# A change to a kernel

A Trainium2 kernel in raw Bass. Each change is traced through the code before it is run; then its result is given, and at the end why.

## The inputs

From the reference program:

~~~python
D_MODEL = 1024
BATCH = 1
SEQ = 256
DEPTH = 1
N_MIXERS = 2
ATT_HEADS = 8
ATT_HEAD_DIM = D_MODEL // ATT_HEADS
MOBA_BLOCK = 256
MOBA_TOPK = 3
MOBA_QUERY_CHUNK = 32
MLSTM_HEADS = 8
MLSTM_DV = D_MODEL // MLSTM_HEADS
MLSTM_DQK = MLSTM_DV // 2
MLSTM_CHUNK = 64
GATE_SOFTCAP = 15.0
D_FF = 4 * D_MODEL
RMS_EPS = 1e-6
N_ATTN_LAYERS = (DEPTH + N_MIXERS - 1) // N_MIXERS
N_MLSTM_LAYERS = DEPTH // N_MIXERS
DEPTH_2 = 2
CHUNK = 64
Q_BLOCK = 128
HEAD_DIM = 64
CONV_WIDTH = D_MODEL // 2
LRU_WIDTH = D_MODEL // 2
CONV_GROUPS = CONV_WIDTH // HEAD_DIM
LRU_HEADS = LRU_WIDTH // HEAD_DIM
SHORT_CONV_K = 3
LRU_CONV_K = 4
RG_C = 8.0
SB_HEADS = D_MODEL // HEAD_DIM
D_FF_2 = ((8 * D_MODEL // 3 + 255) // 256) * 256
N_MOD = 6
EPS = 1e-6
_drawn_inputs = setup_inputs
def setup_inputs(seed=0):
    out = dict(first_inputs(seed))
    for name, value in second_inputs(seed + 1).items():
        if name != "x":
            out[name + "_2"] = value
    return out
def setup_inputs(seed=0):
    import zlib
    import numpy as np
    out = dict(_drawn_inputs(seed))
    spreads = {}
    factors = {'l0_ada_b_2': 2.716,
     'l0_mix_norm_2': 8.0,
     'l0_conv_b_b_2': 64.0,
     'l0_rg_a_w_2': 3.487,
     'l0_rg_a_b_2': 64.0,
     'l0_rg_x_b_2': 64.0,
     'l0_ffn_norm_2': 64.0,
     'l1_ada_b_2': 4.141,
     'l1_mix_norm_2': 64.0,
     'l1_q_norm_2': 64.0,
     'l1_k_norm_2': 64.0,
     'l1_ffn_norm_2': 64.0,
     'l1_w_qkv_2': 2.669,
     'l1_w_out_2': 2.672}
    for name, (base, spread) in spreads.items():
        noise = np.random.default_rng([zlib.crc32(name.encode()), seed]).standard_normal(out[name].shape)
        drawn = base * np.exp(spread * noise) if base else spread * noise
        out[name] = __import__('jax').numpy.asarray(drawn.astype(out[name].dtype))
    for name, factor in factors.items():
        out[name] = (out[name] * factor).astype(out[name].dtype)
    return out
~~~

## The kernel

This version passes the check below. Parts that the changes do not touch are left out, as marked.

~~~python
from contextlib import ExitStack
import concourse.bass as bass
from concourse import mybir
F32 = mybir.dt.float32
F32R = mybir.dt.float32r
ALU = mybir.AluOpType
ACT = mybir.ActivationFunctionType
AX = mybir.AxisListType
P = 128
TOK = 256
NT = TOK // P
D = 1024
KB = D // P
CH = 512
# ... lines 15 to 66 left out
def block_program(nc, a, out):
    ctx = ExitStack()
    with ctx:
# ... lines 70 to 73 left out
        def sem(name):
            return ctx.enter_context(nc.semaphore(name))
# ... lines 76 to 87 left out
        gain = sb("gain", [P, 4, D])
# ... lines 89 to 91 left out
        ones = sb("ones", [P, P])
# ... lines 93 to 98 left out
        sums = sb("sums", [P, 2])
# ... lines 100 to 130 left out
        stick_keep, stick_left, stick_new = (gain[:, n, 0:2 * SC] for n in range(3))
# ... lines 132 to 135 left out
        xr = lru_buf(ada_raw[:, 2, 1024:2048])
        gate_r = lru_buf(scratch[:, 7168:8192])
        gate_i = lru_buf(scratch[:, 8192:9216])
        lru_b = lru_buf(scratch[:, 9216:10240])
        lru_a = lru_buf(xn_flat[:, 0:1024])
        lru_h = lru_buf(xn_flat[:, 1024:2048])
        hbuf = scratch[:, 0:1024].rearrange("p (b n) -> p b n", n=TOK)
        gbuf = scratch[:, 1024:2048].rearrange("p (b n) -> p b n", n=TOK)
        squares = scratch[:, 0:2048].rearrange("p (t n) -> p t n", t=NT)
        htok = scratch[:, 0:1024].rearrange("p (t n) -> p t n", t=NT)
        gtok = scratch[:, 1024:2048].rearrange("p (t n) -> p t n", t=NT)
        sg_h, sg_gate, sg_silu, sg_up = (scratch[:, n * CH:(n + 1) * CH].rearrange("p (b n) -> p b n", n=TOK)
                                         for n in range(4))
        acc = ps("acc", [P, 4, CH])
        ub = ps("ub", [P, 2, CH])
        tp = ps("tp", [P, 2, CH])
        o_bank = [acc[:, b, :] for b in range(4)] + [ub[:, 0, :], ub[:, 1, :], tp[:, 0, :], tp[:, 1, :]]
        def acc_tile(t):
            return acc[:, 2 * t:2 * t + 2, :].rearrange("p b n -> p (b n)")
        def hT_blocks(j):
            return slice(2 * (j % 2), 2 * (j % 2) + 2)
        last_h = aT_hi[:, 0:4, :], aT_lo[:, 0:4, :]
        def chunk_banks(ct):
            c = ct - T0["qkv2"]
            return tp[:, :, :] if c < 0 else acc[:, 2 * (c % 2):2 * (c % 2) + 2, :]
        def pair_out(p):
            bank = acc[:, p // 2, :] if p < 4 else ub[:, p // 2 - 2, :]
            return bank[:, (p % 2) * TOK:(p % 2 + 1) * TOK]
        def out_pairs(n):
            b = slice(2 * n, 2 * n + 2)
            if n < 2:
                return acc[:, n, :].rearrange("p (b n) -> p b n", n=TOK), hT_hi[:, b, :], hT_lo[:, b, :]
            return ub[:, n - 2, :].rearrange("p (b n) -> p b n", n=TOK), aT_hi[:, b, :], aT_lo[:, b, :]
        def sum_bank(m):
            if m in (18, 19):
                return acc[:, 2 + m % 2, :]
            if m < 8:
                return (tp[:, 1, :] if m < 4 else acc[:, 1, :], ub[:, 0, :], ub[:, 1, :], acc[:, 2, :])[m % 4]
            return (tp if m < 12 else ub)[:, m % 2, :]
        def flat(h):
            return h.rearrange("p b n -> p (b n)")
        apart = {2 * u + 1: tuple(flat(part) for part in pair) for u, pair in (
            (U_WO1 + 2, (hT_hi[:, :, :], hT_lo[:, :, :])),
            (U_WIN - 2, (aT_hi[:, 4:KB, :], aT_lo[:, 4:KB, :])),
            (U_WOUT0 + 2, (aT_hi[:, 4:KB, :], aT_lo[:, 4:KB, :])),
            (U_QKV2 - 1, (aT_hi[:, 4:KB, :], aT_lo[:, 4:KB, :])),
            (U_WOUT1 + 2, (aT_hi[:, 0:4, :], aT_lo[:, 0:4, :])))}
        before_in_slot = {v + SLOTS: v - SLOTS for v in apart}
        before_in_slot.update({2 * U_QKV2 + 1: 2 * U_QKV2 - 5, 2 * U_QKV2 + 3: 2 * U_QKV2 - 3})
        def slot_of(v):
            return (v + 2 * (v % 2) * (v > 2 * U_QKV2)) % SLOTS
        def rounded_part(v):
            return apart[v][0] if v in apart else w_hi[:, slot_of(v), :]
        def rest_part(v):
            return apart[v][1] if v in apart else w_lo[:, slot_of(v), :]
        hT_sums = flat(hT_hi[:, :, :]), flat(hT_lo[:, :, :])
        def ada_of(j, t):
            return 3 * (j % 2) + t
        def blocks_in(banks):
            return banks.rearrange("p a (b n) -> p a b n", n=TOK)
        def blocks_of(banks):
            return banks.rearrange("p a (b n) -> p b a n", n=TOK)
        NORMS_T = 3, 5
        def norm_banks(k, t):
            if k in NORMS_T:
                return [acc[:, 2 * t, :], acc[:, 2 * t + 1, :]]
            if k == 1:
                return [acc[:, 0, :], acc[:, 1, :]]
            if k == 2:
                return [tp[:, 0, :], tp[:, 1, :]]
            return [ub[:, 0, :], ub[:, 1, :]] if t else [tp[:, 0, :], tp[:, 1, :]]
        x_loaded = [sem("x_loaded0"), sem("x_loaded1")]
        rows_loaded = sem("rows_loaded")
        small_loaded = sem("small_loaded")
        gain_spread = sem("gain_spread")
        gain_loaded = [sem(f"gain_loaded{n}") for n in range(8)]
        w_loaded = [sem(f"w_loaded{n}") for n in range(SLOTS)]
        hi_done = sem("hi_done")
        lo_done = sem("lo_done")
        w_used = sem("w_used")
        half_done = sem("half_done")
        tile0_first = sem("tile0_first")
        tile0_done = sem("tile0_done")
        tile1_gated = sem("tile1_gated")
        mix_loaded = [sem(f"mix_loaded{n}") for n in range(6)]
        mix_used = sem("mix_used")
        ada_loaded = [sem(f"ada_loaded{n}") for n in range(6)]
        ada_bias = sem("ada_bias")
        ada_used = sem("ada_used")
        ada_sum = sem("ada_sum")
        ada_out = sem("ada_out")
        ada_hi = sem("ada_hi")
        ada_lo = sem("ada_lo")
        ada_gain_done = sem("ada_gain_done")
        consts = sem("consts")
        pool_chain = sem("pool_chain")
        dve_chain = sem("dve_chain")
        act_chain = sem("act_chain")
        cols_T = sem("cols_T")
        cols_done = sem("cols_done")
        lam_exp = sem("lam_exp")
        lam_done = sem("lam_done")
        sq_done = sem("sq_done")
        sq_half = sem("sq_half")
        var_done = sem("var_done")
        x_half = sem("x_half")
        norm_scaled = sem("norm_scaled")
        rstd_done = sem("rstd_done")
        xn_done = sem("xn_done")
        nT_done = sem("nT_done")
        n_hi = sem("n_hi")
        n_lo = sem("n_lo")
        x_ready = sem("x_ready")
        chunk_a = sem("chunk_a")
        chunk_v = sem("chunk_v")
        cT0 = sem("cT0")
        cT1 = sem("cT1")
        cT_a = sem("cT_a")
        cT_v = sem("cT_v")
        v_a = sem("v_a")
        v_v = sem("v_v")
        qk_sq_done = sem("qk_sq_done")
        qk_ss_done = sem("qk_ss_done")
        qk_rstd_done = sem("qk_rstd_done")
        s_ready = sem("s_ready")
        s_max = sem("s_max")
        s_exp = sem("s_exp")
        s_norm = sem("s_norm")
        pT_ready = sem("pT_ready")
        pT_copied = sem("pT_copied")
        o_ready = sem("o_ready")
        o_hi = sem("o_hi")
        o_lo = sem("o_lo")
        new_sticks = sem("new_sticks")
        z_ready = sem("z_ready")
        z_masked = sem("z_masked")
        z_keep = sem("z_keep")
        z_beta = sem("z_beta")
        z_left = sem("z_left")
        z_w = sem("z_w")
        wT_ready = sem("wT_ready")
        wT_copied = sem("wT_copied")
        so_ready = sem("so_ready")
        so_hi = sem("so_hi")
        so_lo = sem("so_lo")
        act_h = sem("act_h")
        h_ready = sem("h_ready")
        g_rest = sem("g_rest")
# ... lines 284 to 319 left out
        gains = [a["norm_mix_pre"][0], a["norm_mix_post"][0], a["norm_ffn_pre"][0], a["norm_ffn_post"][0],
# ... lines 321 to 332 left out
        def _(sp):
# ... lines 334 to 369 left out
            def load_gain(n):
                sp.dma_start(gain[:, n % 4, :], gains[n].partition_broadcast(P)).then_inc(gain_loaded[n], 16)
# ... lines 372 to 393 left out
            for g, name in enumerate(("l0_rg_a_w_2", "l0_rg_x_w_2")):
                for e in range(2):
                    q = slice(LRU_HEAD * e, LRU_HEAD * (e + 1))
# ... lines 397 to 475 left out
            parts = [(t, slice(c * CH, (c + 1) * CH)) for t in range(NT) for c in range(2)]
# ... lines 477 to 481 left out
        def _(pool):
# ... lines 483 to 487 left out
            def start_sums(layer, third, dst=None):
                c = slice(third * UNIT, (third + 1) * UNIT)
# ... lines 490 to 507 left out
            pool.memset(ones[:, :], 1.0).then_inc(consts, 1)
# ... lines 509 to 550 left out
        def _(act):
# ... lines 552 to 555 left out
                act.wait_ge(act_chain, n_chain[0])
            def split_hi(u, i=None, per=0):
                if u >= U_END:
                    return
                for v in range(2 * u, 2 * u + 2):
                    split_part(v, i, per)
            def split_part(v, i=None, per=0):
                act.wait_ge(w_loaded[v % SLOTS], plus(16 * (v // SLOTS + 1), i, 16 * 2 * per // SLOTS))
                if v in before_in_slot:
                    act.wait_ge(w_used, before_in_slot[v] + 1)
                elif v >= SLOTS:
                    act.wait_ge(w_used, plus(v - SLOTS + 1, i, 2 * per))
                act.activation(rounded_part(v), w_raw[:, v % SLOTS, :], ACT.Copy).then_inc(hi_done, 1)
            def splits(u0, u1):
                for u in range(u0, u1):
                    split_hi(u)
            n_sq = [0]
            def row_square(t, src):
                n_sq[0] += 1
                act.activation(squares[:, t, :], src, ACT.Square, accum_out=sums[:, t:t + 1]).then_inc(sq_done, 1)
            def half_rstd(t, h, first):
                n_sq[0] += 1
                act.wait_ge(sq_done, n_sq[0])
                act.wait_ge(var_done, first)
                chained(act.activation(log_var[:, t:t + 1], half_sums[:, 2 * t + h:2 * t + h + 1], ACT.Ln,
                                       bias=var[:, t:t + 1]))
                act.activation(rstd[:, t:t + 1], log_var[:, t:t + 1], ACT.Exp, scale=-0.5).then_inc(rstd_done, 1)
            def half_square(t, h, src, done):
                act.activation(squares[:, t, h * CH:(h + 1) * CH], src, ACT.Square, scale=D ** -0.5,
                               accum_out=half_sums[:, 2 * t + h:2 * t + h + 1]).then_inc(done, 1)
            n_norm = [0]
            def norm(u, layer=None, parts=(0, 0, 0, 0)):
                k = n_norm[0]
                n_norm[0] += 1
                ada_parts(layer, parts[0], parts[1])
                for t in range(NT):
                    act.wait_ge(x_ready, 2 * (k - 1) + t + 1)
                    row_square(t, x[:, t, :])
                    if k == 4 or t == 1:
                        split_part(2 * u + 2 + t)
                    ada_parts(layer, parts[1 + t], parts[2 + t])
                    if t == 0:
                        norm_hi(k, 0)
                    if t == 0 and k in (3, 5):
                        split_part(2 * u + 2)
                norm_hi(k, 1)
            def norm_hi(k, t, groups=(0, 1)):
                for g in groups:
                    act.wait_ge(nT_done, 4 * k + 2 * t + g + 1)
                    act.activation(aT_hi[:, 4 * g:4 * g + 4, t * P:(t + 1) * P],
                                   norm_banks(k, t)[g].rearrange("p (b n) -> p b n", n=P), ACT.Copy).then_inc(n_hi, 1)
            def ada_parts(layer, n0, n1):
                for n in range(n0, n1):
                    c = ADA_ORDER[layer][n]
                    if layer and c == 10:
                        act.wait_ge(x_ready, 8)
                    act.wait_ge(ada_sum, 12 * layer + n + 1)
                    dst = mod[:, c * CH:(c + 1) * CH] if c < 10 else gate_ffn[:, (c - 10) * CH:(c - 9) * CH]
                    act.activation(dst, sum_bank(12 * layer + n), ACT.Copy).then_inc(ada_out, 1)
            def copy_chunk(u, bank, ct):
                act.wait_ge(w_used, parts_to(u + 2))
                if ct >= 2:
                    act.wait_ge(cT1, ct - 1)
                act.activation(tokbuf[:, ct % 2, 0, :], bank, ACT.Copy).then_inc(chunk_a, 1)
            def copy_features(u, bank, dst, b):
                act.wait_ge(w_used, parts_to(u + 2))
                act.activation(dst[:, b:b + 3:2, :], bank.rearrange("p (b n) -> p b n", n=TOK), ACT.Copy).then_inc(cT_a, 1)
            def copy_T(dst, ct, b, scale=1.0):
                act.wait_ge(cT0, ct + 1)
                act.activation(dst[:, b:b + 2, :], chunk_banks(ct)[:, 0, :].rearrange("p (b n) -> p b n", n=TOK),
                               ACT.Copy, scale=scale).then_inc(cT_a, 1)
# ... lines 627 to 633 stand in the diff
                act.wait_ge(consts, 1)
                for t in range(NT):
                    act.wait_ge(x_loaded[t], 16)
                    row_square(t, x[:, t, :])
                    act.wait_ge(sq_done, n_sq[0])
                    chained(act.activation(log_var[:, t:t + 1], sums[:, t:t + 1], ACT.Ln, scale=1.0 / D, bias=eps[:, 0:1]))
# ... lines 640 to 648 stand in the diff
            first_norm(U_QKV1)
            act.activation(ones_r[:, :], ones[:, :], ACT.Copy)
            def rounded(dst, src):
                act.activation(dst[0], src, ACT.Copy).then_inc(ada_hi, 1)
            for step, n in ATT_STEPS:
                if step == "H":
                    split_hi(U_QKV1 + n)
                elif step == "X":
                    act.wait_ge(cols_T, 1)
                    act.activation(cols[:, :, 0:N_ROWS], ub[:, 0, 0:64].rearrange("p (b r) -> p b r", r=16)[:, :, 0:N_ROWS],
                                   ACT.Copy).then_inc(cols_done, 1)
                    act.activation(silu_c[:, :], ub[:, 0, 64:64 + KB], ACT.Silu).then_inc(cols_done, 1)
                    act.wait_ge(cols_done, 1)
                    chained(act.activation(lam[:, 0, :], cols[:, :, R_LAMBDA], ACT.Abs))
                    act.preload_act_table_set("natural_log_exp_and_others")
                    act.activation(lam[:, 1, :], lam[:, 0, :], ACT.Exp, scale=-1.0).then_inc(lam_exp, 1)
                elif step == "E" and n == 0:
                    copy_chunk(U_QKV1, acc[:, 0, :], T0["qkv1"])
                elif step == "E" and n < 4:
                    copy_features(U_QKV1 + 2 * n, acc[:, 2 * (n % 2), :], qkT, 4 * QKV_CHUNKS[n])
                elif step == "E":
                    copy_v(U_QKV1 + 2 * n, n - 4)
                elif step == "T":
                    copy_T(qkT, T0["qkv1"], 4 * QKV_CHUNKS[n])
                elif step == "A":
                    act.wait_ge(s_max, n + 1)
                    r = n % 4
                    for t, lo, w in ((0, 0, P), (1, P, TOK)):
                        act.activation(prob[:, r, lo:lo + w], prob[:, r, lo:lo + w], ACT.Exp, scale=DH ** -0.5,
                                       bias=att_nmax[:, r, t:t + 1], accum_out=att_sum[:, r, t:t + 1]).then_inc(s_exp, 1)
                elif step == "W":
                    act.wait_ge(pT_ready, n + 1)
                    act.activation(probT[:, n, :], tp[:, n % 2, 0:SC], ACT.Copy).then_inc(pT_copied, 1)
                elif step == "V":
                    act.wait_ge(o_ready, n + 1)
                    act.activation(aT_hi[:, n, :], o_bank[n][:, 0:TOK], ACT.Copy).then_inc(o_hi, 1)
            def mlp_norm(u):
                n_norm[0] += 1
                act.wait_ge(tile0_first, 1)
                half_square(0, 0, acc[:, 0, :], sq_half)
                act.wait_ge(tile0_done, 1)
                half_square(0, 1, acc[:, 1, :], sq_done)
                half_rstd(0, 1, 1)
                act.wait_ge(w_used, parts_to(u - 1))
                half_square(1, 0, acc[:, 2, :], sq_half)
                act.wait_ge(x_half, 1)
                half_square(0, 0, x[:, 0, 0:CH], sq_half)
                act.wait_ge(x_ready, 1)
                half_square(0, 1, x[:, 0, CH:D], sq_done)
                half_rstd(0, 1, 3)
                act.wait_ge(post_scaled, 2)
                half_square(1, 1, acc[:, 3, :], sq_done)
                half_rstd(1, 1, 2)
                norm_hi(1, 0)
                split_part(2 * u + 2)
                split_part(2 * u + 3)
                act.wait_ge(x_half, 2)
                half_square(1, 0, x[:, 1, 0:CH], sq_half)
                act.wait_ge(x_ready, 2)
                half_square(1, 1, x[:, 1, CH:D], sq_done)
                half_rstd(1, 1, 4)
                ada_parts(0, 0, 2)
                norm_hi(1, 1)
            mlp_norm(U_MLP)
            def mlp_first(u):
                ada_parts(0, 2, 4)
                split_hi(u + 2)
                act.wait_ge(w_used, parts_to(u + 2))
                act.activation(gtok, tp[:, :, :], ACT.Relu).then_inc(act_h, 1)
                split_hi(u + 3)
                act.wait_ge(h_T, 1)
# ... lines 720 to 752 left out
            def win_norm(u):
# ... lines 754 to 769 left out
                norm_hi(2, 0)
# ... lines 771 to 778 left out
                norm_hi(2, 1)
# ... lines 780 to 936 left out
        def _(dve):
# ... lines 938 to 947 left out
            def split_part(v, i=None, per=0):
                dve.wait_ge(hi_done, hi_count(v, i, per))
                dve.tensor_tensor(rest_part(v), w_raw[:, v % SLOTS, :], rounded_part(v).bitcast(F32),
                                  ALU.subtract).then_inc(lo_done, 1)
# ... lines 952 to 959 left out
            def norm_rows(t, g, shift, out=0):
# ... lines 961 to 963 left out
                for g in range(2):
                    if out:
                        dve.wait_ge(ada_out, out + g + 1)
                    c = slice(g * CH, (g + 1) * CH)
                    dve.scalar_tensor_tensor(xn[:, t, c], src[:, c], rstd[:, t:t + 1], by[:, c], ALU.mult,
                                             op).then_inc(xn_done, 1)
            def norm_lo(t, q):
# ... lines 971 to 973 left out
                part = (slice(None), slice(4 * q, 4 * q + 4), slice(t * P, (t + 1) * P))
                bank_lo(aT_lo[part], aT_hi[part], norm_banks(k, t)[q].rearrange("p (b n) -> p b n", n=P)).then_inc(n_lo, 1)
            half = slice(0, CH), slice(CH, D)
# ... lines 977 to 1045 left out
            def columns(n):
                return slice(0, D) if n is None else slice(n * CH, (n + 1) * CH)
# ... lines 1048 to 1090 left out
                dve.wait_ge(tile0_first, n // 2 + 1)
                gated(0, g_mod, 0)
                if out:
                    split_part(2 * u_end + 1)
                dve.wait_ge(tile0_done, n + 1)
                gated(0, g_mod, 1).then_inc(x_ready, 1)
                dve.wait_ge(x_ready, 2 * n + 1)
                norm_scale(0, g)
                dve.wait_ge(w_used, parts_to(u_end - 1))
                gated(1, g_mod, 0)
                norm_rows(0, g, shift, out)
                if not out:
                    split_part(2 * u_end + 1)
                dve.wait_ge(w_used, parts_to(u_end))
                gated(1, g_mod, 1).then_inc(x_ready, 1)
                norm_lo(0, 0)
                if out:
                    norm_lo(0, 1)
                dve.wait_ge(x_ready, 2 * n + 2)
                if out:
                    norm_scale(1, g)
                else:
                    dve.tensor_tensor(xn[:, 1, 0:CH], x[:, 1, 0:CH], g[:, 0:CH], ALU.mult).then_inc(norm_scaled, 1)
                    norm_lo(0, 1)
                    dve.tensor_tensor(xn[:, 1, CH:D], x[:, 1, CH:D], g[:, CH:D], ALU.mult).then_inc(norm_scaled, 1)
                    dve.wait_ge(norm_scaled, 4)
                norm_rows(1, g, shift)
                split_part(2 * u_end + 2)
                norm_lo(1, 0)
                split_part(2 * u_end + 3)
                norm_lo(1, 1)
            def ada(slot, loads, third, col, before, i=None, per=0, step=0, src=None, dst=None):
                dve.wait_ge(ada_loaded[slot], plus(16 * loads, i, 16 * step))
                if before:
                    dve.wait_ge(ada_used, plus(before, i, per))
                part = mod[:, third * UNIT:(third + 1) * UNIT] if dst is None else dst
                dve.scalar_tensor_tensor(part, ada_slot[slot] if src is None else src, silu_c[:, bass.ds(col, 1)], part,
                                         ALU.mult, ALU.add).then_inc(ada_used, 1)
            def ada_mix(n):
                if n == 0:
                    dve.wait_ge(cols_done, 2)
                    dve.wait_ge(ada_bias, 16 * 3)
                dve.wait_ge(mix_loaded[n % 6], 16 * (n // 6 + 1))
                if n >= 2:
                    dve.wait_ge(mix_used, n - 1)
                part = mod[:, n % 2 * D:(n % 2 + 1) * D]
                dve.scalar_tensor_tensor(part, mix_slot[n % 6], silu_c[:, n // 2:n // 2 + 1], part,
                                         ALU.mult, ALU.add).then_inc(mix_used, 1)
            n_rests = [0]
            def rounded_rest(dst, src):
                n_rests[0] += 1
                dve.wait_ge(ada_hi, n_rests[0])
                dve.tensor_tensor(dst[1], src, dst[0].bitcast(F32), ALU.subtract).then_inc(ada_lo, 1)
            def ada_gain(layer, c, out):
                dve.wait_ge(ada_out, out)
                g = 4 + 2 * layer + (c == 4)
                dve.wait_ge(gain_loaded[g], 16)
                part = mod[:, c * D:(c + 1) * D]
                dve.scalar_tensor_tensor(part, part, 1.0, gain[:, g % 4, :], ALU.add, ALU.mult).then_inc(ada_gain_done, 1)
            def copy_chunk(u, bank, ct):
                dve.wait_ge(w_used, parts_to(u + 2))
                if ct >= 2:
                    dve.wait_ge(cT1, ct - 1)
                dve.tensor_copy(tokbuf[:, ct % 2, 1, :], bank).then_inc(chunk_v, 1)
            def copy_features(u, bank, dst, b):
                dve.wait_ge(w_used, parts_to(u + 2))
                dve.tensor_copy(dst[:, b + 1:b + 4:2, :], bank.rearrange("p (b n) -> p b n", n=TOK)).then_inc(cT_v, 1)
            def copy_T(dst, ct, b, scale=1.0):
                dve.wait_ge(cT1, ct + 1)
                dve.tensor_scalar(dst[:, b + 2:b + 4, :], chunk_banks(ct)[:, 1, :].rearrange("p (b n) -> p b n", n=TOK),
                                  scale, None, ALU.mult).then_inc(cT_v, 1)
            def copy_v(u, n):
                dve.wait_ge(w_used, parts_to(u + 2))
                dve.tensor_copy(vtok[:, 1, n * CH:(n + 1) * CH], acc[:, 2 * n + 1, :]).then_inc(v_v, 1)
            for t in range(NT):
# ... lines 1166 to 1172 stand in the diff
                    split_part(2 * U_QKV1)
                    norm_lo(0, 0)
                    split_part(2 * U_QKV1 + 1)
            norm_lo(0, 1)
            norm_lo(1, 0)
            norm_lo(1, 1)
            def lambda_columns():
                dve.wait_ge(lam_exp, 1)
                e, s, s2, q, m = (lam[:, n, :] for n in (1, 3, 4, 5, 6))
                chained(dve.tensor_scalar(lam[:, 2, :], e, 2.0, None, ALU.add))
                chained(dve.reciprocal(lam[:, 2, :], lam[:, 2, :]))
                chained(dve.tensor_tensor(s, e, lam[:, 2, :], ALU.mult))
                chained(dve.tensor_tensor(s2, s, s, ALU.mult))
                chained(dve.tensor_scalar(q, s2, 1.0 / 19.0, None, ALU.mult))
                for n in range(8, 0, -1):
                    chained(dve.scalar_tensor_tensor(q, q, 1.0 / (2 * n + 1), s2, ALU.add, ALU.mult))
                chained(dve.scalar_tensor_tensor(q, q, 1.0, s, ALU.add, ALU.mult))
                chained(dve.tensor_scalar(m, cols[:, :, R_LAMBDA], -1.0, 0.0, ALU.mult, ALU.max))
                chained(dve.scalar_tensor_tensor(q, q, 2.0, m, ALU.mult, ALU.add))
                chained(dve.tensor_scalar(lam[:, 8, :], q, RG_C, None, ALU.mult))
                dve.tensor_scalar(lam[:, 9, :], q, -RG_C, None, ALU.mult).then_inc(lam_done, 1)
            def att_max_of(h):
                r = h % 4
                dve.wait_ge(s_ready, h + 1)
                if h >= 4:
                    dve.wait_ge(pT_ready, h - 3)
                slope = 2.0 ** (-8.0 * (h + 1) / HEADS)
                chained(dve.scalar_tensor_tensor(prob[:, r, :], neg_dist[:, :], slope * DH ** 0.5, ub[:, h % 2, 0:SC],
                                                 ALU.mult, ALU.add))
                dve.reduce_max(att_max[:, r, 0:1], prob[:, r, 0:P], AX.X)
                chained(dve.reduce_max(att_max[:, r, 1:2], prob[:, r, P:SC], AX.X))
                dve.tensor_scalar(att_nmax[:, r, :], att_max[:, r, :], -DH ** -0.5, None, ALU.mult).then_inc(s_max, 1)
            def att_norm(h):
                r = h % 4
                dve.wait_ge(s_exp, 2 * h + 2)
                chained(dve.reciprocal(att_rsum[:, r, :], att_sum[:, r, :]))
                for t, lo, n in ((0, 0, P), (1, P, TOK)):
                    dve.tensor_scalar(prob[:, r, lo:lo + n], prob[:, r, lo:lo + n], att_rsum[:, r, t:t + 1], None,
                                      ALU.mult).then_inc(s_norm, 1)
            for step, n in ATT_STEPS:
                if step == "L":
                    split_lo(U_QKV1 + n)
                elif step == "J":
                    split_part(2 * U_QKV1 + n)
                elif step == "Y":
                    lambda_columns()
                elif step == "E" and n == 0:
                    copy_chunk(U_QKV1, acc[:, 1, :], T0["qkv1"])
                elif step == "E" and n < 4:
                    copy_features(U_QKV1 + 2 * n, acc[:, 2 * (n % 2) + 1, :], qkT, 4 * QKV_CHUNKS[n])
                elif step == "E":
                    copy_v(U_QKV1 + 2 * n, n - 4)
                elif step == "T":
                    copy_T(qkT, T0["qkv1"], 4 * QKV_CHUNKS[n])
                elif step == "S":
                    if n == 0:
                        dve.wait_ge(consts, 5)
                    att_max_of(n)
                elif step == "A":
                    att_norm(n)
                elif step == "G":
                    ada_mix(n)
                elif step == "V":
                    dve.wait_ge(o_hi, n + 1)
                    bank_lo(aT_lo[:, n, :], aT_hi[:, n, :], o_bank[n][:, 0:TOK]).then_inc(o_lo, 1)
            dve.wait_ge(gain_loaded[1], 16)
            dve.wait_ge(gain_loaded[2], 16)
            dve.wait_ge(mix_used, 16)
            mlp_norm(U_MLP, gain[:, 1, :], gain[:, 2, :])
            def ada_third(j, t, i=None):
                before = 3 * j - 2 + t if j > 1 else max(2 * j + t - 1, 0)
# ... lines 1244 to 1304 left out
            dve.wait_ge(gain_loaded[3], 16)
            dve.wait_ge(ada_gain_done, 1)
            win_norm(U_WIN, gain[:, 3, :], G_M, SH_M)
# ... lines 1308 to 1494 left out
        def _(pe):
            def part_ready(v, i=None, per=0):
                pe.wait_ge(lo_done, plus(v + 1, i, 2 * per))
            def project_tile(v, t, k, outp, op_hi, op_lo, start, stop):
                wh, wl, q = rounded_part(v), rest_part(v), slice(t * P, (t + 1) * P)
                for n in range(2):
                    c = slice(n * CH, (n + 1) * CH)
# ... lines 1502 to 1505 left out
            def project(u, h, bank, i=None, per=0, first=0, operand=None, lo_count=0, parts=(0, 1)):
                op_hi, op_lo = operand or (aT_hi[:, 4 * h:4 * h + 4, :], aT_lo[:, 4 * h:4 * h + 4, :])
                if lo_count:
                    for q in range(2):
                        part_ready(2 * u + q, i, per)
                        for t in range(NT):
                            for k in range(2 * q, 2 * q + 2):
                                c = slice((k % 2) * CH, (k % 2 + 1) * CH)
# ... lines 1514 to 1517 left out
                    for q in range(2):
                        for t in range(NT):
                            for k in range(2 * q, 2 * q + 2):
                                c = slice((k % 2) * CH, (k % 2 + 1) * CH)
# ... lines 1522 to 1531 left out
            def down_block(v, k, t, n, start, stop, lo=True, operand=(hT_hi, hT_lo)):
                wh, wl, q, c = rounded_part(v), rest_part(v), slice(t * P, (t + 1) * P), slice(n * CH, (n + 1) * CH)
# ... lines 1534 to 1600 left out
            def project_T(u, h, banks, i=None, per=0):
                for q in range(2):
                    v = 2 * u + q
                    part_ready(v, i, per)
                    for f in range(2):
                        outp = banks[f][:, h * TOK:(h + 1) * TOK]
                        for k in range(4):
                            c, b = slice(k * HALF + f * P, k * HALF + (f + 1) * P), 4 * q + k
# ... lines 1609 to 1613 left out
            def project_T_wide(u, banks, i=None, per=0):
                for q in range(2):
                    v = 2 * u + q
                    part_ready(v, i, per)
                    for k in range(4):
                        b = 4 * q + k
                        c = [slice(k * HALF + f * P, k * HALF + (f + 1) * P) for f in range(2)]
# ... lines 1621 to 1719 left out
                    products(t, 2, aT_hi, rest_part)
                pe.wait_ge(n_lo, 4)
                products(1, 2, aT_lo, rounded_part).then_inc(w_used, 1)
                pe.wait_ge(hi_done, hi_count(2 * u + 3))
                for t in range(NT):
                    products(t, 3, aT_hi, rounded_part)
                    products(t, 3, aT_lo, rounded_part)
                part_ready(2 * u + 3)
                for t in range(NT):
                    last = products(t, 3, aT_hi, rest_part, end=True)
                last.then_inc(w_used, 1)
            def no_sums():
                return None
            def hidden_T(h, out):
                n = h.shape[-1] // P
                for b in range(n):
                    for t in range(NT):
                        q = (b % 2) * TOK + t * P
                        last = pe.transpose(out[:, b // 2, q:q + P], h[:, t, b * P:(b + 1) * P], ident[:, :])
                last.then_inc(h_T, 1)
            def out_unit(u, order, n, operand=None, lo_count=0, parts=(0, 1)):
                c, h = order[n]
                project(u + n, h, lambda t: acc[:, 2 * t + c, :], first=order[0][1], operand=operand,
                        lo_count=lo_count, parts=parts)
            def out_last(u, order, lo_count=0, sums=()):
                v, h = 2 * u + 4, order[2][1]
                op_hi, op_lo = aT_hi[:, 4 * h:4 * h + 4, :], aT_lo[:, 4 * h:4 * h + 4, :]
                def tile(t, p):
                    return project_tile(v + p, t, 2 * (p % 2), acc[:, 2 * t + p // 2, :], op_hi, op_lo, False, p % 2 == 1)
                if lo_count:
                    for p, t in ((0, 0), (0, 1), (1, 0)):
                        part_ready(v + p)
                        for n in range(2):
                            for w in (rounded_part(v + p), rest_part(v + p)):
                                pe.matmul(acc[:, 2 * t, :], op_hi[:, 2 * p + n, t * P:(t + 1) * P],
                                          w[:, n * CH:(n + 1) * CH], start=False, stop=False)
                    pe.wait_ge(y_lo, lo_count)
                    for p, t in ((0, 0), (0, 1), (1, 0)):
                        for n in range(2):
                            last = pe.matmul(acc[:, 2 * t, :], op_lo[:, 2 * p + n, t * P:(t + 1) * P],
                                             rounded_part(v + p)[:, n * CH:(n + 1) * CH], start=False,
                                             stop=p == 1 and n == 1)
                        if t == 1:
                            last.then_inc(w_used, 1)
                    last.then_inc(tile0_first, 1)
                else:
                    part_ready(v)
                    tile(0, 0)
                    tile(1, 0).then_inc(w_used, 1)
                    part_ready(v + 1)
                    tile(0, 1).then_inc(tile0_first, 1)
                for p in (2, 3):
                    part_ready(v + p)
                    last = tile(0, p)
                last.then_inc(tile0_done, 1)
                if sums:
                    ada_sums(1, *sums)
                for p in (1, 2, 3):
                    tile(1, p).then_inc(w_used, 1)
            def chunk_T(ct, before):
                if before:
                    pe.wait_ge(cT_a, before)
                    pe.wait_ge(cT_v, before)
                par = ct % 2
                for g, done in enumerate((cT0, cT1)):
                    for b in range(2):
                        for t in range(NT):
                            last = pe.transpose(chunk_banks(ct)[:, g, b * TOK + t * P:b * TOK + (t + 1) * P],
                                                tokbuf[:, par, t, (2 * g + b) * P:(2 * g + b + 1) * P], ident[:, :])
                    last.then_inc(done, 1)
            pe.wait_ge(consts, 1)
            def warm_up(n):
                for _ in range(n):
# ... lines 1793 to 1801 stand in the diff
            def scores(h, q, k):
                pe.matmul(ub[:, h % 2, 0:P], q[:, 0:P], k[:, 0:P], start=True, stop=True)
                return pe.matmul(ub[:, h % 2, P:SC], q[:, P:TOK], k[:, :], start=True, stop=True)
            def weights_T(h, w):
                for n in range(3):
                    last = pe.transpose(tp[:, h % 2, n * P:(n + 1) * P], w[:, n * P:(n + 1) * P], ident[:, :])
                return last
            def weighted(o, wT, v0, v1):
                pe.matmul(o[:, 0:P], v0, wT[:, 0:P], start=True, stop=True)
                pe.matmul(o[:, P:TOK], v0, wT[:, P:2 * P], start=True, stop=False)
                return pe.matmul(o[:, P:TOK], v1, wT[:, 2 * P:SC], start=False, stop=True)
            weights = chunks = 0
            for step, n in ATT_STEPS:
                if step == "U" and 1 < n < 12:
                    c = n // 2
                    if c >= 2 and n % 2 == 0:
                        pe.wait_ge(cT_a, C0["qkv1"] + c - 1)
                        pe.wait_ge(cT_v, C0["qkv1"] + c - 1)
                    if 1 <= c < 4:
                        project_T(U_QKV1 + n, n % 2, [acc[:, 2 * (c % 2) + p, :] for p in range(2)])
                    else:
                        project(U_QKV1 + n, n % 2, lambda t: acc[:, 2 * (c % 2) + t, :])
                elif step == "U" and n >= 12:
                    pe.wait_ge(o_lo, 8 if n >= 14 else 4)
                    if n < 14:
                        out_unit(U_WO1, OUT_LO_FIRST, n - 12)
                    elif n == 14:
                        out_last(U_WO1, OUT_LO_FIRST)
                elif step == "X":
                    pe.wait_ge(rows_loaded, 16 * 7)
                    for b in range(LB):
                        pe.transpose(ub[:, 0, 16 * b:16 * b + N_ROWS], rows[:, b * P:(b + 1) * P], ident[0:N_ROWS, 0:N_ROWS])
                    pe.transpose(ub[:, 0, 64:64 + KB], c_rows[:, :], ident[0:KB, 0:KB]).then_inc(cols_T, 1)
                elif step == "T":
                    pe.wait_ge(chunk_a, T0["qkv1"] + 1)
                    pe.wait_ge(chunk_v, T0["qkv1"] + 1)
                    chunk_T(T0["qkv1"], C0["qkv1"])
                    chunks = n + 1
                elif step == "S":
                    if n == 0:
                        pe.wait_ge(cols_done, 2)
                    pe.wait_ge(cT_a, C0["qkv1"] + (4 if n >= HEADS // 2 else 2))
                    pe.wait_ge(cT_v, C0["qkv1"] + (4 if n >= HEADS // 2 else 2))
                    if n >= 2:
                        pe.wait_ge(s_max, n - 1)
                    scores(n, qkT[:, n, :], qkT[:, HEADS + n, :]).then_inc(s_ready, 1)
                elif step == "W":
                    pe.wait_ge(s_norm, 2 * n + 2)
                    pe.wait_ge(cT_a, C0["qkv1"] + chunks)
                    pe.wait_ge(cT_v, C0["qkv1"] + chunks)
                    if n >= 2:
                        pe.wait_ge(pT_copied, n - 1)
                    weights_T(n, prob[:, n % 4, :]).then_inc(pT_ready, 1)
                    weights = n + 1
                elif step == "V":
                    pe.wait_ge(v_a, 2)
                    pe.wait_ge(v_v, 2)
                    pe.wait_ge(pT_copied, HEADS if n >= 6 else n + 1)
                    if n >= 4:
                        pe.wait_ge(s_max, HEADS)
                    f = slice(n * DH, (n + 1) * DH)
                    weighted(o_bank[n][:, 0:TOK], probT[:, n, :], vtok[:, 0, f], vtok[:, 1, f]).then_inc(o_ready, 1)
            ub_banks = ub[:, 0, :], ub[:, 1, :]
            tp_banks = tp[:, 0, :], tp[:, 1, :]
            def rounded_sums(m, halves, n, of=(0, 1)):
                pe.wait_ge(ada_lo, n)
                for i in of:
                    hi, lo = (part[i] for part in halves)
                    out = sum_bank(m + i) if len(hi.shape) == 2 else blocks_of_bank(sum_bank(m + i), hi.shape[-1])
                    pe.matmul(out, ones_r[:, :], hi, start=True, stop=False)
                    pe.matmul(out, ones_r[:, :], lo, start=False, stop=True).then_inc(ada_sum, 1)
            def blocks_of_bank(bank, n):
# ... lines 1874 to 1876 left out
            def ada_sums(layer, n0, n1):
                for n in range(n0, n1):
# ... lines 1879 to 1882 left out
                    pe.matmul(sum_bank(m), ones[:, :], of[:, c * CH:(c + 1) * CH], start=True,
# ... lines 1884 to 1999 left out
            def pair_scores(p):
                for q, k, lo in ((slice(0, P), slice(0, P), 0), (slice(P, TOK), slice(0, TOK), P)):
                    for e in range(2):
                        f = slice(SB_DH * e, SB_DH * (e + 1))
                        last = pe.matmul(ub[:, e, lo:lo + k.stop], qkT[f, p, q], qkT[f, KB + p, k], start=True, stop=True)
                return last
            def pair_weighted(p):
                out = pair_out(p)
                for v, q, w in ((0, slice(0, TOK), slice(0, TOK)), (1, slice(P, TOK), slice(TOK, SC))):
                    for e in range(2):
                        f = slice(SB_DH * e, SB_DH * (e + 1))
# ... lines 2011 to 2013 left out
            for step, n in STICK_STEPS:
# ... lines 2015 to 2041 left out
                elif step == "W":
# ... lines 2043 to 2045 left out
                    for e in range(2):
                        for b in range(3):
                            q = slice(e * SC + b * P, e * SC + (b + 1) * P)
# ... lines 2049 to 2079 left out
~~~

## The check

Each version is built for the chip and then run in the instruction-level simulator with its race detector on. The run must end, and the outputs must be finite and agree with the reference within bounds. A version can fail by a data race, a semaphore race, a deadlock, NaN or inf, wrong values, a read of memory that it has not written, or a refusal by the build. The simulator fills memory that was never written with NaN and refuses most reads of bytes that still belong to an earlier tile.

## Change 1, to the kernel above

~~~diff
--- before.py
+++ after.py
@@ -627,7 +627,7 @@
             def copy_v(u, n):
                 act.wait_ge(w_used, parts_to(u + 2))
                 act.activation(vtok[:, 0, n * CH:(n + 1) * CH], acc[:, 2 * n, :], ACT.Copy).then_inc(v_a, 1)
-            act.dma_start(gain[0:P:P // 2, 0, 0:CH], gains[0].rearrange("(a n) -> a n", a=2)).then_inc(gain_loaded[0], 16)
+            act.dma_start(gain[0:P:P // 4, 0, 0:TOK], gains[0].rearrange("(a n) -> a n", a=4)).then_inc(gain_loaded[0], 16)
             def first_norm(u):
                 n_norm[0] += 1
                 act.preload_act_table_set("natural_log_exp_and_others")
@@ -640,9 +640,8 @@
                     act.activation(rstd[:, t:t + 1], log_var[:, t:t + 1], ACT.Exp, scale=-0.5).then_inc(rstd_done, 1)
                     if t == 0:
                         split_part(2 * u)
-                        norm_hi(0, 0, (0,))
                         split_part(2 * u + 1)
-                norm_hi(0, 0, (1,))
+                        norm_hi(0, 0)
                 split_part(2 * u + 2)
                 norm_hi(0, 1)
                 split_part(2 * u + 3)
@@ -1166,7 +1165,7 @@
                 n_rstd[0] += 1
                 dve.wait_ge(rstd_done, n_rstd[0])
                 for c in range(2):
-                    dve.wait_ge(gain_spread, c + 1)
+                    dve.wait_ge(gain_spread, 4)
                     dve.scalar_tensor_tensor(xn[:, t, c * CH:(c + 1) * CH], x[:, t, c * CH:(c + 1) * CH], rstd[:, t:t + 1],
                                              acc[:, 2 + c, :], ALU.mult, ALU.mult).then_inc(xn_done, 1)
                 if t == 0:
@@ -1793,9 +1792,10 @@
                     pe.matmul(ub[:, 0, :], ones[:, :], ones[:, :].unsqueeze(1).broadcast_to([P, 4, P]), start=True, stop=True)
             warm_up(3)
             pe.wait_ge(gain_loaded[0], 16)
-            for n in range(2):
-                q = slice(n * P // 2, n * P // 2 + 1)
-                pe.matmul(acc[:, 2 + n, :], ones[q, :], gain[q, 0, 0:CH], start=True, stop=True).then_inc(gain_spread, 1)
+            for n in (0, 2, 1, 3):
+                q = slice(n * P // 4, n * P // 4 + 1)
+                pe.matmul(acc[:, 2 + n // 2, n % 2 * TOK:(n % 2 + 1) * TOK], ones[q, :], gain[q, 0, 0:TOK], start=True,
+                          stop=True, tile_position=(n * P // 4, 0)).then_inc(gain_spread, 1)
             warm_up(1)
             pe.wait_ge(consts, 2)
             first_entry(U_QKV1, (acc[:, 0, :], acc[:, 1, :]))
~~~

### Trace

1. Hunks in order.
 - ACT `dma_start`: the first gain row goes to partitions 0, 32, 64, 96 of `gain[:, 0, 0:256]` in four pieces, instead of partitions 0 and 64 in two. It still increments `gain_loaded[0]` by 16.
 - ACT `first_norm`: both groups of `norm_hi(0, 0)` now follow `split_part(2 * u + 1)` inside the t == 0 trip. Semaphores touched: `nT_done`, `n_hi`, `hi_done`.
 - DVE first norm: the waits on `gain_spread` change from 1 and 2 to 4 and 4.
 - PE: four K=1 matmuls in the order 0, 2, 1, 3, 256 columns each, with `tile_position=(32n, 0)`. They write `acc` banks 2 and 3 and increment `gain_spread` four times.

2. DMA shapes. The destination `gain[0:P:P // 4, 0, 0:TOK]` has 128/32 = 4 rows of 256. The source of 1024 values, rearranged with a=4, is [4, 256], so partition 32n gets gain columns 256n to 256n+255. The partition step is in dim 0, where it belongs for a DMA. Four rows give k = 4, and the issuing sequencer supplies the other 12 increments. `pe.wait_ge(gain_loaded[0], 16)` therefore still means that all data has landed. Shape and completion agree.

3. Does each matmul read written bytes? `q` is 0:1, 32:33, 64:65, 96:97. `gain[q, 0, 0:TOK]` is exactly a written row. `ones[q, :]` comes from the Pool memset over all partitions, which `pe.wait_ge(consts, 1)` covers. No row outside the four is read.

4. Output placement:
 - n=0: bank 2, columns 0:256, gain 0:256.
 - n=2: bank 3, columns 0:256, gain 512:768.
 - n=1: bank 2, columns 256:512, gain 256:512.
 - n=3: bank 3, columns 256:512, gain 768:1024.

 DVE reads `acc[:, 2 + c, :]` for gain columns 512c to 512c+511, which matches. Multiplying by 1.0 over one row broadcasts it over 128 output partitions.

5. Could the second `start=True` in a bank spoil the first half? n=1 clears the written bits over bank 2 in all four quadrants, including those set by n=0. It clears bits, not data. n=0 is a complete group with `stop=True`, and nothing accumulates on it later. The values of n=0 survive.

6. Operand rules. The row position must equal the operand start partition, one of 0/32/64/96. It is 0, 64, 32, 96 for both `ones[q]` and `gain[q]`. The column position is 0 and the output starts at PSUM partition 0 with 128 columns of the array. Each output is 1024 bytes inside a 2048-byte bank. Nothing here breaks a stated operand rule.

7. ACT order, t = 0. The old order was split 2u, n_hi group 0, split 2u+1, the t = 1 statistics, then n_hi group 1. Now ACT waits for `nT_done` 1 and 2 before the t = 1 statistics. Can that close a cycle? `split_part(2 * u)` and `split_part(2 * u + 1)` are the first parts and need their weight loads. DVE needs `rstd_done` 1 and `gain_spread` 4, then produces both halves of `xn[:, 0, :]` before its own `split_part(2 * U_QKV1)`, so both t = 0 transpose groups have their input without any t = 1 result. DVE's later `norm_lo(0, 0)` needs an n_hi increment that follows. The body of `first_entry` is left out, but the `nT_done` count 4k + 2t + g + 1 puts (0,0) and (0,1) before (1,0). The printed lines show no cycle.

8. DVE wait of 4. The increments number exactly 4, all before `first_entry`. PE matmuls complete in program order, so a count of 4 covers both banks. With c = 0 DVE now waits longer than before, which costs time only. Any other wait on `gain_spread`, such as before `load_gain(4)` refills `gain[:, 0, :]`, would be in left-out SP lines and is not judged.

9. How do the four matmuls stand to each other on PE? They occupy row tiles 0, 64, 32 and 96, so they are different row tiles of the array. The Trainium skill's tensor-engine page says that matmuls in distinct row groups run concurrently, with starts about 4 ns apart. 256 columns stream for over 100 ns even warm. n=0 is thus still streaming into bank 2 when n=1, two instructions later, begins writing bank 2. The same holds for n=2 and n=3 in bank 3. Does the 0, 2, 1, 3 order separate them? It puts one instruction between two writers of a bank, and that instruction sits in another row tile and does not delay the next. In-order completion does not prevent overlap.

10. Is that overlap forbidden? The Trainium skill's PSUM page says that two TensorE writes from different row tiles of one tiling mode into one bank and quadrant collide: an error at four or more fp32 columns, and software must synchronise them. Here there are 256 columns and all four quadrants. The only waits before the group are `consts` and `gain_loaded[0]`, and there is none between the members. The `.then_inc(gain_spread, 1)` on each is waited on by DVE, not by PE between n=0 and n=1.

11. Compare the removed code: row tile 0 wrote bank 2 and row tile 64 wrote bank 3, one bank per row tile. `pair_scores` likewise writes `ub[:, e, ...]`, with e also choosing the 64-row tile. The change drops this separation for the gain row.

12. Neighbours. `warm_up` writes `ub` bank 0 with all rows, so it shares no bank with the four. `first_entry` receives banks 0 and 1 of `acc`. DVE reads banks 2 and 3 only after the count of 4. No further conflict shows.

13. Weighing. Data layout, values, counts and the ACT reorder all hold on the printed lines. The one fault found is the unordered pair n=0/n=1 in bank 2, with its twin n=2/n=3 in bank 3. It arises at the start of the kernel, before any other doubtful place. It would be reported as a PSUM bank conflict. The uncertainty is whether the simulator's detector treats row tiles of one engine as concurrent; if it takes PE order as sufficient, the version passes. The forecast is a data race.

Verdict before the run: it fails with a data race (chance of passing: 42 in 100).

### Result

The version failed with a data race.

~~~text
PsumBankConflict: PSUM bank conflict (core 0): PE WRITE(acc) and the earlier PE WRITE(acc) both use PSUM bank 2, partitions 0-31, and nothing orders them: the earlier instruction is PE instruction #4 and engine PE is only synchronized with PE instructions through #0. PSUM collision: two Tensor Engine matmuls from different row tiles (stationary operands at SBUF partitions 0 and 32, tiling mode 32x128) write the same PSUM bank quadrant (partitions 0-127 and 0-127) without ordering. The PE array runs different row tiles of one tiling mode concurrently; on trn2 this is NRT error 1004 (PSUM_COLLISION) at 4 or more fp32 columns per matmul and silently wrong sums at 1-2 columns.
Prior Instruction I-3745 :  PE Matmult wait:S[gain_loaded0]>=16 out=[dt.float32@acc_set+1024:[[2048, 128], [1, 256]]] in=[dt.float32@gain_set:[[4096, 1], [1, 256]], dt.float32@ones_set:[[128, 1], [1, 128]]] start_tensor_calc=True stop_tensor_calc=True tile_size=(32, 128) tile_position=(0, 0)  update:S[gain_spread]++1
Current Instruction I-3747 :  PE Matmult out=[dt.float32@acc_set+1280:[[2048, 128], [1, 256]]] in=[dt.float32@gain_set+131072:[[4096, 1], [1, 256]], dt.float32@ones_set+4096:[[128, 1], [1, 128]]] start_tensor_calc=True stop_tensor_calc=True tile_size=(32, 128) tile_position=(32, 0)  update:S[gain_spread]++1
~~~

## Trying a fix

Steps 9 and 10 found it: I-3745 is n=0, stationary partition 0, columns 0:256 of bank 2; I-3747 is n=1, partition 32, at byte offset 1024. A repair must make PE wait for the first pair's completion before the second; that also covers n=2 and n=3.

~~~diff
--- before.py
+++ after.py
@@ -1794,4 +1794,6 @@
             pe.wait_ge(gain_loaded[0], 16)
             for n in (0, 2, 1, 3):
+                if n == 1:
+                    pe.wait_ge(gain_spread, 2)
                 q = slice(n * P // 4, n * P // 4 + 1)
                 pe.matmul(acc[:, 2 + n // 2, n % 2 * TOK:(n % 2 + 1) * TOK], ones[q, :], gain[q, 0, 0:TOK], start=True,
~~~

Before n=1 the only increments of gain_spread come from n=0 and n=2, so a count of 2 means that both have completed; the later two increments follow the wait. Both banks are then ordered, and the total of 4 for DVE stays. No cycle arises, because the first pair needs nothing from the second. The remaining risk is a left-out wait on gain_spread that still expects a total of 2, or a fault hidden in the ACT reorder. Chance of passing: 88 in 100.

The patched version passed the check.

The run confirms that the wait between the pairs suffices in the check; the version was not run on a chip. It cures the fault and keeps the four pieces, but gives up overlap between the pairs. "byte offset 1024" counts from the start of bank 2; in the message +1024 belongs to I-3745 and I-3747 has +1280, both in elements. "must make PE wait" is too strong: separate banks per row tile would also do.

## Why change 1 failed

The Trainium skill's PSUM page and the message give the deciding rule: software must order writes from different row tiles of one tiling mode into one bank and quadrant. Before the change, row tile 0 had bank 2 and row tile 64 had bank 3, so the lines needed no wait. A run on a chip would meet the fault too: the page reports error 1004 at four or more fp32 columns, and each matmul here writes 256.

The trace in hindsight. The forecast was right, and steps 9 and 10 decided it. The result settles the doubt in step 13: the checker does not accept PE queue order across row tiles. Step 7's finding of no cycle rested partly on the left-out body of `first_entry`; the patched version keeps the ACT reorder and ran to its end without deadlock. Step 8 left unseen waits on `gain_spread` open, and with four increments none failed the check. Step 11's "64-row tile" for `pair_scores` rests on `SB_DH`, whose value is not printed. The twin pair in bank 3 is ordered by the same wait.

To carry over. When matmuls use more than one row tile, list row tile, PSUM bank and quadrants for each. Two from different row tiles of one tiling mode need different banks or quadrants, or a completion wait or an explicit drain between them; disjoint columns and issue order are not enough.
